# A change to a kernel

A Trainium2 kernel in raw Bass. Each change is traced through the code before it is run; then its result is given, and at the end why.

## The inputs

From the reference program:

~~~python
D_MODEL = 1024
BATCH = 1
SEQ = 256
DEPTH = 2
GRID_W = 64
CTX_LEN = 256
N_EVEN = (DEPTH + 1) // 2
N_ODD = DEPTH // 2
D_FF = 4 * D_MODEL
N_MOD = 6
EPS = 1e-6
F32 = jnp.float32
MLA_HEADS = 8
MLA_NOPE = 64
MLA_ROPE = 32
MLA_V = 64
MLA_QK = MLA_NOPE + MLA_ROPE
MLA_Q_RANK = 3 * D_MODEL // 8
MLA_KV_RANK = D_MODEL // 4
ROPE_THETA = 10000.0
Q_BLOCK = 128
GLA_HEADS = 4
GLA_DK = 64
GLA_DV = 128
GLA_GATE_RANK = 16
GLA_GATE_NORM = 16.0
GLA_CHUNK = 64
GDN_HEADS = 8
GDN_DK = 64
GDN_DV = 128
GDN_CONV = 3
GDN_CHUNK = 64
EVEN_SPLITS = (MLA_Q_RANK, MLA_KV_RANK, MLA_ROPE,
               GLA_HEADS * GLA_DK, GLA_HEADS * GLA_DK, GLA_HEADS * GLA_DV, GLA_HEADS * GLA_DV,
               2 * GLA_GATE_RANK)
EVEN_IN = 2240
MIX_WIDTH = MLA_HEADS * MLA_V + GLA_HEADS * GLA_DV
GDN_QKV = 2 * GDN_HEADS * GDN_DK + GDN_HEADS * GDN_DV
ODD_SPLITS = (GDN_QKV, GDN_HEADS * GDN_DV, 2 * GDN_HEADS, 2 * GDN_HEADS)
ODD_IN = 3104
GDN_WIDTH = GDN_HEADS * GDN_DV
HEAD_DIM = 64
def setup_inputs(seed=0):
    out = dict(first_inputs(seed))
    for name, value in second_inputs(seed + 1).items():
        if name != "x":
            out[name + "_2"] = value
    return out
def setup_inputs(seed=0):
    import zlib
    import numpy as np
    out = dict(_drawn_inputs(seed))
    spreads = {}
    factors = {'mla_q_norm': 8.0,
     'mla_kv_norm': 6.1,
     'gla_gate_bias': 5.291,
     'gla_o_norm': 4.798,
     'gdn_o_norm': 3.016,
     'mem_norm_2': 4.318,
     'b_gate_r_2': 42.192,
     'b_gate_i_2': 8.0,
     'sinks_2': 11.147,
     'norm_kv_2': 8.0}
    for name, (base, spread) in spreads.items():
        noise = np.random.default_rng([zlib.crc32(name.encode()), seed]).standard_normal(out[name].shape)
        drawn = base * np.exp(spread * noise) if base else spread * noise
        out[name] = jnp.asarray(drawn.astype(out[name].dtype))
    for name, factor in factors.items():
        out[name] = (out[name] * factor).astype(out[name].dtype)
    return out
~~~

## The kernel

This version passes the check below. Parts that the changes do not touch are left out, as marked.

~~~python
import numpy as np
import concourse.bass as bass
from concourse import mybir
from contextlib import ExitStack
F32 = mybir.dt.float32
F32R = mybir.dt.float32r
ALU = mybir.AluOpType
ACT = mybir.ActivationFunctionType
AX = mybir.AxisListType
P = 128
D = 1024
KB = D // P
LAT = 256
CTX = 256
T = LAT + CTX
TB = T // P
# ... lines 17 to 20 left out
MH, NOPE, ROPE, MV = 8, 64, 32, 64
# ... lines 22 to 25 left out
GFB = GH * GDK // P
C = 64
NCH = T // C
# ... lines 29 to 35 left out
NH, NDK, NDV = 8, 64, 128
QKB = NH * NDK // P
VB = NH * NDV // P
O_G = 2 * NH * NDK + NH * NDV
O_AB = O_G + NH * NDV
# ... lines 41 to 47 left out
SQH, SKH = 12, 4
# ... lines 49 to 53 left out
AHEAD = 4
TILE = KB * P
UNITS = 12
# ... lines 57 to 60 left out
        self.sem = ctx.enter_context(nc.semaphore(name))
        self.total = 0
    def take(self, n=1):
        base = self.total
# ... lines 65 to 71 left out
    same = (i[:, None] // C) == (i[None, :] // C)
# ... lines 73 to 101 left out
    half = HD // 8
# ... lines 103 to 122 left out
    at, out = 0, {}
# ... lines 124 to 137 left out
def two_block_kernel(nc, d, out):
    ctx = ExitStack()
    with ctx:
# ... lines 141 to 156 left out
        tmp = sb("tmp", [P, 2, T])
# ... lines 158 to 166 left out
        bank = [ctx.enter_context(nc.psum_tensor(f"bank{i}", [P, 512], F32)) for i in range(8)]
# ... lines 168 to 171 left out
        def vector(name):
            at, n = VCOL[name]
            return vec[:, at:at + n]
        ident, ones, ones_half = table("ident"), table("ones"), table("ones_half")
        upto = table("upto").rearrange("p (z i) -> p z i", z=2)
# ... lines 177 to 194 left out
        block_done = sig("block_done")
        evac_act, evac_dve = sig("evac_act"), sig("evac_dve")
# ... lines 197 to 200 left out
        def link(eng, ins):
            chain.total += 1
            ins.then_inc(chain.sem, 1)
            eng.wait_ge(chain.sem, chain.total)
        class Tiles:
            count = 0
            every = []
            def __init__(self, n, source, kb=KB, cols=P):
                self.n, self.source, self.kb, self.cols, self.body = n, source, kb, cols, None
                self.first = Tiles.count
                Tiles.count += n
                Tiles.every.append(self)
            def landing(self, t):
                return ring[:, (self.first + t) % RAW, 0:self.kb * self.cols].rearrange("p (k c) -> p k c", k=self.kb)
            def parts(self, t):
                s, c = (self.first + t) % AHEAD, self.cols
                return tuple((lambda k, x=x: x[:, s, k * c:(k + 1) * c]) for x in (w_hi, w_lo))
            def stationary(self, t):
                s, c = (self.first + t) % AHEAD, self.cols
                return tuple((lambda k, x=x: x[:, s, k * c:k * c + P]) for x in (w_hi, w_lo))
            def two(self, t):
                s = (self.first + t) % AHEAD
                assert s % 2 == 0
                return tuple((lambda k, x=x: x[:, s:s + 2, k * P:(k + 1) * P]) for x in (w_hi, w_lo))
            def wait(self, pe, t, body=None):
                g = self.first + t
                pe.wait_ge(lo_done[g % AHEAD].sem, after(g // AHEAD + 1, body, 1 / AHEAD))
            def done(self, t, block=UNITS - 1):
                return UNITS * (self.first + t) + block + 1
# ... lines 230 to 235 left out
        def split_hi(act, g, body=None):
            if body is None and g >= Tiles.count:
                return
            act.wait_ge(here[g % RAW].sem, after(16 * (g // RAW + 1), body, 16 / RAW))
            if g >= AHEAD:
                act.wait_ge(block_done.sem, after(UNITS * (g - AHEAD + 1), body, UNITS))
            nc.scalar.activation(w_hi[:, g % AHEAD, :], ring[:, g % RAW, :], ACT.Copy).then_inc(hi_done[g % AHEAD].sem, 1)
        def split_lo(dve, g, body=None):
            if body is None and g >= Tiles.count:
                return
            dve.wait_ge(hi_done[g % AHEAD].sem, after(g // AHEAD + 1, body, 1 / AHEAD))
            nc.vector.tensor_tensor(w_lo[:, g % AHEAD, :], ring[:, g % RAW, :], w_hi[:, g % AHEAD, :].bitcast(F32),
                                    ALU.subtract).then_inc(lo_done[g % AHEAD].sem, 1)
# ... lines 249 to 251 left out
        def cols_of(w, c0, n, kb=KB):
            return w[0:kb * P, c0:c0 + n].rearrange("(k p) c -> p k c", p=P)
# ... lines 254 to 260 left out
            def bank(self, n):
                return bank[self.first + n % self.banks]
# ... lines 263 to 269 left out
        def product(pe, dst, lhs, rhs, nk, start=True, stop=True, before=None):
# ... lines 271 to 275 left out
        def split_product(pe, dst, lhs, rhs, nk, start=True, stop=True, before=None):
            for k in range(nk):
                if before is not None:
                    before(k)
                pe.matmul(dst, lhs[0](k), rhs[0](k), start=start and k == 0, stop=False)
                pe.matmul(dst, lhs[0](k), rhs[1](k), start=False, stop=False)
                last = pe.matmul(dst, lhs[1](k), rhs[0](k), start=False, stop=stop and k == nk - 1)
            return last
        def split_products(pe, dsts, lhss, rhs, nk, ready):
            for k in range(nk):
                ready(k)
                last = [split_product(pe, dst, tuple((lambda _, x=x: x(k)) for x in lhs), tuple((lambda _, x=x: x(k)) for x in rhs),
                                      1, start=k == 0, stop=k == nk - 1) for dst, lhs in zip(dsts, lhss)]
            return last
        class Operand:
# ... lines 291 to 295 left out
            def act(self, act, k):
                nc.scalar.activation(self.view(x_hi, k), self.source(k), ACT.Copy).then_inc(xh_done.sem, 1)
# ... lines 298 to 301 left out
            def ready(self, pe, k):
                pe.wait_ge(xl_done.sem, self.base_lo + k + 1)
        def split_x(width, start=0):
            return tuple((lambda k, x=x: x[:, k, start:start + width]) for x in (x_hi, x_lo))
        class Norm:
# ... lines 307 to 310 left out
            def act_squares(self, act, ready=None):
                for k in range(0, self.nk, 2):
                    if ready is not None:
                        ready(act, k)
                    nc.scalar.activation(self.sq(k), self.src(k), ACT.Square).then_inc(sq_act.sem, 1)
            def dve_squares(self, dve, ready=None):
                for k in range(1, self.nk, 2):
                    if ready is not None:
                        ready(dve, k)
                    nc.vector.tensor_tensor(self.sq(k), self.src(k), self.src(k), ALU.mult).then_inc(sq_dve.sem, 1)
            def pe_sums(self, pe):
                for k in range(self.nk):
# ... lines 323 to 326 left out
                    last = pe.matmul(BSUM[:, 0:self.w], ones, self.sq(k), start=k == 0, stop=k == self.nk - 1)
                last.then_inc(sums_done.sem, 1)
            def act_root(self, act):
                act.wait_ge(sums_done.sem, self.sum + 1)
                nc.scalar.activation(rstd[:, 0:self.w], BSUM[:, 0:self.w], ACT.Ln, scale=1.0 / self.n,
                                     bias=eps_col).then_inc(root_done.sem, 1)
                act.wait_ge(root_done.sem, self.root + 1)
                nc.scalar.activation(rstd[:, 0:self.w], rstd[:, 0:self.w], ACT.Exp, scale=-0.5)\
# ... lines 335 to 340 stand in the diff
            def __init__(self, layer, which, width):
                self.l, self.which, self.w = layer, which, width
                self.parts = 2 if width == T else 1
                self.norm = Norm(lambda k: h[:, k, 0:width], lambda k: a[:, k, 0:width], KB, width, D)
                self.scaled, self.hi, self.lo = scaled.take(KB), xh_done.take(KB), xl_done.take(KB)
            def halves(self, k):
                for z in range(self.parts):
                    yield slice(z * LAT, (z + 1) * LAT), z, mod[:, self.l, 3 * self.which * KB + k, z:z + 1]
            def dve(self, dve):
                dve.wait_ge(gains_done.sem, 2 * self.l + self.which + 1)
                self.norm.wait(dve)
# ... lines 352 to 371 left out
            def ready(self, pe, k):
                pe.wait_ge(xl_done.sem, self.lo + k + 1)
# ... lines 374 to 376 left out
        def act_silu_c(act):
# ... lines 378 to 380 left out
            nc.scalar.activation(c_split[:, :], vec[:, 0:KB * 4 + P], ACT.Copy).then_inc(c_parts.sem, 1)
            act.wait_ge(silu_done.sem, 1)
            act.wait_ge(c_parts.sem, 1)
            nc.scalar.activation(c_view[:, :, 0:2], silu_c[:, :, :], ACT.Copy).then_inc(c_parts.sem, 1)
# ... lines 385 to 391 left out
        class Ada:
# ... lines 393 to 396 left out
            def pe_rows(self, pe, t):
                if t == 0:
                    pe.wait_ge(silu_done.sem, 2)
                self.tiles.wait(pe, 2 * t)
                self.tiles.wait(pe, 2 * t + 1)
# ... lines 402 to 408 left out
                ins.then_inc(block_done.sem, 2 * UNITS)
            def pe_turn(self, pe, t):
                pe.wait_ge(evac_act.sem, self.lin.base + t + 1)
# ... lines 412 to 487 left out
        def dve_ada(dve, turned, layer, j0, n):
            dve.wait_ge(ada_turned.sem, turned)
            bias = vector("ada_b").rearrange("p (l j) -> p l j", l=2)[:, layer, j0:j0 + n]
# ... lines 491 to 524 left out
        def pe_even_in(pe):
# ... lines 526 to 531 left out
            for n, (t, c0, m, (dst, i)) in enumerate(even_blocks):
                if n < 2:
                    continue
                t, done, inc, last = even_sync(n)
# ... lines 536 to 548 left out
        def act_even_in(act):
            for n, (t, c0, m, (dst, i)) in enumerate(even_blocks):
                t, done, inc, last = even_sync(n)
# ... lines 552 to 584 left out
        cv.at = 2 * HIDDEN
# ... lines 586 to 630 left out
        def act_mla_project(act):
# ... lines 632 to 634 left out
            for n in range(MH + TB):
                act.wait_ge(mla_mm.sem, MH + n + 1)
                src, dst = (kv_lin.bank(n)[0:NOPE, :], kT[0:NOPE, n, :]) if n < MH else (kv_lin.bank(n)[:, :], vt[:, n - MH, :])
# ... lines 638 to 668 left out
            def wait(self, eng, s, u):
                if u >= 0:
                    eng.wait_ge(s.sem, self.b[s.sem] + u + 1)
# ... lines 672 to 783 left out
            def ready(pe, i):
                hd = i * P // LAT
                if i % (LAT // P) == 0 and hd < MH:
                    pe.wait_ge(rope_done.sem, 2 + hd // 2)
                    pe.wait_ge(copied.sem, hd + 1)
                if i == 0:
                    pe.wait_ge(evac_act.sem, kv_lin.base + MH + TB)
                if i == 1:
                    pe.wait_ge(rope_done.sem, 3)
# ... lines 793 to 812 left out
        cg.at = even_at
        decay = cg(2 * GFB, T)
        qdec, kinv, kend = cg(2 * GFB, T), cg(2 * GFB, T), cg(2 * GFB, T)
        ktok = cg(2 * GFB, TB, P)
# ... lines 817 to 828 left out
        def half(x):
            return slice(x * C, (x + 1) * C)
# ... lines 831 to 933 left out
        def dve_gla(dve):
# ... lines 935 to 948 left out
            for q in range(2 * GFB):
                z = q // GFB
                for hh in range(2):
# ... lines 952 to 954 left out
                    src = bank[6 + hh][:, :].rearrange("p (t i) -> p t i", t=TB)
# ... lines 956 to 961 left out
            for q in range(2 * GFB):
                z, f = q // GFB, q % GFB
                dve.wait_ge(G["updates"], q + 1)
                for n in range(NCH - 1):
                    c = ORDER[z][n]
                    add = bank[c % 2 + 6 * (q % 2)][:, (c // 2) * P:(c // 2 + 1) * P]
# ... lines 968 to 984 left out
        class Projection:
# ... lines 986 to 995 left out
            def done(self, n):
                return n * (UNITS * self.per) + UNITS * (self.tiles.first + self.per)
# ... lines 998 to 1036 left out
        def whole(kb=KB):
# ... lines 1038 to 1053 left out
        class Mlp:
# ... lines 1055 to 1077 left out
            def act(self, act):
                for up, down, res, base in self.parts:
                    def empty(i, n, b):
# ... lines 1081 to 1083 left out
                        nc.scalar.activation(tmp[:, u, 0:self.w], up.lin.bank(u)[:, 0:self.w], ACT.Relu).then_inc(relus.sem, 1)
# ... lines 1085 to 1109 left out
        def squares_ready(total):
            def wait(eng, k):
                if k < 2:
                    eng.wait_ge(evac_dve.sem, total)
            return wait
        def pe_rest0(pe):
            pe.wait_ge(G["roots"], GH)
# ... lines 1117 to 1139 left out
        n3 = Modulated(1, 0, T)
        co = Carve()
        qf, kf = co(QKB, LAT), co(QKB, T)
        vtok, ktk = co(TB, NH * NDV), co(TB, NH * NDK)
        sg = co(VB, LAT)
        ab, la, beta = co(TB, 4 * NH), co(TB, 2 * NH), co(TB, 2 * NH)
        gsum, eg, kef, betaw = co(TB, 2 * NH), co(TB, 2 * NH), co(TB, 2 * NH), co(TB, 2 * NH)
        gend = co(NCH, 2, NH // 2)
        gsm = co(TB, 2 * NH)
        vf = co(2, T)
        co.at -= 2 * T
        BT, BA = co(2, NH, C), co(2, NH, C)
        qdc = co(2, NH // 2, P)
        first_state = co(2, NH // 2, NDV)
        BX, BXT, BY, BC = (co(2, NH, P) for _ in range(4))
        kends = BA
        def state(i, z, hp, rows=slice(0, P)):
            if i % 3 == 0:
                return first_state[rows, z, hp, :]
            if i % 3 == 1:
                return tmp[rows, z, hp * P:(hp + 1) * P]
            return mix[rows, 2 * z + hp // 2, LAT + (hp % 2) * P:LAT + (hp % 2 + 1) * P]
        def WT(z, c):
            return mix[:, 4 + 2 * z + c, LAT:T].rearrange("p (h i) -> p h i", h=NH // 2)
# ... lines 1164 to 1174 stand in the diff
        OS["mixed"] = odd_mixed.sem
        sg_lin = Linear(evac_act, VB)
        def odd_width(n):
            return LAT if n < QKB or n >= NB_CONV else T
        def odd_dst(n):
            if n < QKB:
                return qf[:, n, :]
            return kf[:, n - QKB, :] if n < 2 * QKB else vf[:, n % 2, :]
        def odd_done(n):
            return odd_tiles.done(n)
        def pe_odd_in(pe):
            def turn(n):
                j = n - 2 * QKB
                pe.wait_ge(OS["silu"], n + 1)
                if j >= 2:
                    pe.wait_ge(OS["vals"], j - 1)
# ... lines 1191 to 1202 stand in the diff
                width = odd_width(n)
# ... lines 1204 to 1246 stand in the diff
            return vector("gdn_conv_w").rearrange("p (t n) -> p t n", t=3)[:, tap, n:n + 1]
        def act_odd_in(act):
            def silu(n):
                act.wait_ge(OS["mixed"], n + 1)
                nc.scalar.activation(odd_dst(n), odd_dst(n), ACT.Silu).then_inc(OS["silu"], 1)
            def vals(j):
# ... lines 1253 to 1258 stand in the diff
                if n >= 2 * QKB + 2:
                    vals(n - 2 * QKB - 2)
                act.wait_ge(block_done.sem, odd_done(n))
                if n >= 2 * QKB + 2:
                    act.wait_ge(OS["turned"], n - 2 * QKB - 1)
# ... lines 1264 to 1302 stand in the diff
                x = odd_lin.bank(n)[:, 0:width].rearrange("p (s t) -> p s t", t=LAT)
                y = odd_dst(n).rearrange("p (s t) -> p s t", t=LAT)
                link(dve, nc.vector.scalar_tensor_tensor(out=y[:, :, 1:], in0=x[:, :, 0:LAT - 1], scalar=conv_w(0, n),
                                                         in1=y[:, :, 1:], op0=ALU.mult, op1=ALU.add))
# ... lines 1307 to 1346 stand in the diff
        TBS = ((2, 3), (3, 2), (0, 1), (1, 0))
        LEVELS = 5
        levels = table("levels").rearrange("p (z l c) -> p z l c", z=2, l=LEVELS)
        pairs = table("pairs").rearrange("p (z c) -> p z c", z=2)
        strict = table("strict").rearrange("p (z c) -> p z c", z=2)
        upto64 = table("upto64").rearrange("p (z c) -> p z c", z=2)
        eye64 = table("eye64")
        def heads(m):
            return m.rearrange("p (o c) -> p o c", o=1).broadcast_to((P, NH, C))
        def per_head(m, n=C):
            return m.rearrange("p (h o) -> p h o", o=1).broadcast_to((P, NH, n))
# ... lines 1358 to 1364 left out
        def pe_pair(pe, p):
            lat = p >= 2
            us = [(z, 2 * p + z) for z in range(2)]
            if p == 0:
                pe.wait_ge(gdn_tables.sem, 16)
                pe.wait_ge(OS["cumsd"], 2)
                pe.wait_ge(OS["ktok"], QKB)
# ... lines 1372 to 1474 left out
            if lat:
# ... lines 1476 to 1478 left out
                for b in range(4):
                    par, h2 = b // 2, b % 2
# ... lines 1481 to 1498 left out
        def act_pair(act, p):
            lat = p >= 2
            us = [(z, 2 * p + z) for z in range(2)]
            for z, u in us:
                if lat:
# ... lines 1504 to 1506 left out
                    for par in range(2):
                        for hq in range(2):
                            src = gview(z, hq).rearrange("p (h r) i -> p h r i", r=2)[half(par), :, par, :]
# ... lines 1510 to 1539 left out
        def dve_pair(dve, p):
# ... lines 1541 to 1619 left out
            for st in range(2):
# ... lines 1621 to 1632 left out
                for z, u in us:
# ... lines 1634 to 1642 left out
                    for hp in range(4):
                        add = zb(z, 2)[:, hp * P:(hp + 1) * P]
# ... lines 1645 to 1652 left out
            if lat:
                for b in range(4):
                    par, h2 = b // 2, b % 2
                    dve.wait_ge(N["o"], 4 * (p - 2) + b + 1)
                    for z in range(2):
                        t = slice(TBS[p][z] * P, (TBS[p][z] + 1) * P)
                        dst = mix[:, :, t].rearrange("p (h r) t -> p h r t", r=2)[:, 2 * h2:2 * h2 + 2, par, :]
                        src = obank(b)[:, :].rearrange("p (h z t) -> p h z t", h=2, z=2)[:, :, z, :]
# ... lines 1661 to 1677 left out
        def pool_pair(pool, p):
            lat = p >= 2
            us = [(z, 2 * p + z) for z in range(2)]
            if p == 0:
                pool.wait_ge(gdn_tables.sem, 16)
                pool.wait_ge(evac_act.sem, sg_lin.base + VB)
                pool.wait_ge(OS["cums"], 1)
                pool.wait_ge(OS["cumsd"], 2)
# ... lines 1686 to 1688 left out
            for z, u in us:
                if p >= 1:
                    pool.wait_ge(N["u"], u - 1)
                nc.gpsimd.tensor_tensor(beta_below(z), heads(strict[:, z, :]),
                                        per_head(beta[:, TBS[p][z], z * NH:(z + 1) * NH]), ALU.mult).then_inc(N["eb"], 1)
# ... lines 1694 to 1703 left out
            for z, u in us:
                tb = TBS[p][z]
                pool.wait_ge(OS["ge"], 3)
                pool.wait_ge(N["xb"], u + 1)
                pool.wait_ge(N["at"], u + 1)
                nc.gpsimd.tensor_tensor(kends[:, z], ktk[:, tb, :].rearrange("p (h c) -> p h c", h=NH),
                                        per_head(kef[:, tb, z * NH:(z + 1) * NH]), ALU.mult).then_inc(N["kend"], 1)
        OT = {n: sig("odd_out_" + n).sem for n in ("squares", "sums", "roots", "merged")}
        osq, oroot = a[:, 0:4, :], a[:, 4:8, :]
        def obuf(x, i):
            return x[:, i, :]
        def two_heads(i):
            return mix[:, 2 * i:2 * i + 2, 0:LAT]
        def as_heads(x):
            return x.rearrange("p (h t) -> p h t", h=2)
        def pe_odd_out(pe):
            for i in range(4):
# ... lines 1721 to 1726 stand in the diff
            for i in range(4):
                act.wait_ge(OT["sums"], 4 if i >= 2 else i + 1)
                nc.scalar.activation(obuf(oroot, i), bank[i][:, :], ACT.Ln, scale=1.0 / NDV, bias=eps_col)\
                    .then_inc(OT["roots"], 1)
            for i in range(4):
# ... lines 1732 to 1737 stand in the diff
                                                         in1=as_heads(obuf(oroot, i)), op0=ALU.mult, op1=ALU.mult))
                nc.vector.tensor_tensor(two_heads(i), two_heads(i), sg[:, 2 * i:2 * i + 2, :], ALU.mult)\
                    .then_inc(OT["merged"], 1)
        odd_x = Operand(lambda k: mix[:, k, 0:LAT], KB, slice(0, LAT))
        odd_out = Projection(lambda n, r: dyn(d["gdn_w_out"][0], n * P), whole(), KB, LAT, split_x(LAT), evac_dve)
        odd_res = Residual(odd_out, 1, 0)
        mlp1 = Mlp(1, LAT)
        final = Norm(lambda k: h[:, k, 0:LAT], lambda k: a[:, k, 0:LAT], KB, LAT, D)
        def pe_layer1(pe):
            n3.norm.pe_sums(pe)
# ... lines 1748 to 1773 left out
        def dve_layer1(dve):
# ... lines 1775 to 1787 left out
            final.wait(dve)
# ... lines 1789 to 1800 left out
        ca.at = F2B * LAT
# ... lines 1802 to 1805 left out
        ca.at = HIDDEN
# ... lines 1807 to 1814 left out
        B = {n: sig("b2_" + n) for n in b2_names}
# ... lines 1816 to 1839 left out
            def ready(self, pe, k):
                self.x.ready(pe, k)
# ... lines 1842 to 1868 left out
            def ready(self, eng, k):
                eng.wait_ge(B["post"].sem, self.base + k + 1)
        class Blocks:
# ... lines 1872 to 1898 left out
            def done(self, n):
                m = len(self.blocks)
                return self.tiles.done(n) if n < m else self.tiles.done(m, 0 if n + 1 < self.n else 2 * UNITS - 1)
# ... lines 1902 to 1986 left out
        for hd in range(SQH):
            kv, par = hd // (SQH // SKH), hd % 2
# ... lines 1989 to 2049 left out
        def act_second(act):
# ... lines 2051 to 2054 left out
            for n in range(LB):
                act.wait_ge(block_done.sem, in_a.done(n))
                nc.scalar.activation(xc[:, n, :], in_a.lin.bank(n)[:, 0:LAT], ACT.Identity, scale=cw[:, 3, n:n + 1],
                                     bias=vector("conv_b_2")[:, n:n + 1]).then_inc(B["scaled"].sem, 1)
# ... lines 2059 to 2072 left out
            for j, (dst, name) in enumerate(((gr, "b_gate_r_2"), (gi, "b_gate_i_2"))):
                for n in range(LB):
                    act.wait_ge(B["gate_mm"].sem, LB * j + n + 1)
                    nc.scalar.activation(dst[:, n, :], gate_lin.bank(LB * j + n)[:, 0:LAT], ACT.Sigmoid,
                                         bias=vector(name)[:, n:n + 1]).then_inc(evac_act.sem, 1)
# ... lines 2078 to 2111 left out
        def dve_second(dve):
# ... lines 2113 to 2141 left out
            dve.wait_ge(evac_act.sem, gate_lin.base + 2 * LB)
# ... lines 2143 to 2173 left out
        def sp_end(sp):
            for k in range(0, KB, 4):
                sp.wait_ge(B["post"].sem, ffn_b.post.base + k + 4)
                sp.dma_start(out[:, k:k + 4, :], h[:, k:k + 4, 0:LAT]).then_inc(stored.sem, 16)
            sp.wait_ge(stored.sem, 32)
        stored = sig("stored")
        def sp_tiles(sp, g):
            def load(t, source, loop=None):
# ... lines 2182 to 2185 left out
                if at >= RAW:
                    sp.wait_ge(lo_done[(at - RAW) % AHEAD].sem, after((at - RAW) // AHEAD + 1, loop, 1 / AHEAD))
                sp.dma_start(dst, source).then_inc(here[at % RAW].sem, 16)
            if g.body is None:
                for t in range(g.n):
                    if g is ada_a_tiles and t == RAW:
                        sp.dma_start(h[:, :, :], d["xt"]).then_inc(loaded.sem, 16)
                        sp.dma_start(tab[:, 0:TURN_AT + TURN_SIZES[0]], d["tab"]).then_inc(loaded.sem, 16)
                    load(t, g.source(t))
            else:
                with sp.Fori(0, g.n // g.body) as i:
# ... lines 2197 to 2201 left out
            if k < 2:
                eng.wait_ge(loaded.sem, 16 * SMALL)
        block = ctx.enter_context(nc.Block())
        @block.sync
        def _(sp):
            sp.dma_start(vec[:, :], d["vec"]).then_inc(vec_here.sem, 16)
            for group in Tiles.every:
# ... lines 2209 to 2215 stand in the diff
                    sp.wait_ge(scaled.sem, n3.scaled + KB)
                    sp.dma_start(h[:, :, LAT:T], d["memt"]).then_inc(B["mem"].sem, 16)
                    sp.wait_ge(N["oc"], 8)
                    sp.dma_start(turn(2), d["tab2"]).then_inc(B["mem"].sem, 16)
                    for z, name in enumerate(("w_gate_r_2", "w_gate_i_2")):
                        sp.dma_start(w_gates[z], d[name][0].rearrange("h i j -> i h j")).then_inc(B["gate_w"].sem, 16)
                sp_tiles(sp, group)
            sp_end(sp)
        @block.gpsimd
        def _(pool):
# ... lines 2226 to 2229 left out
        def _(act):
            act_silu_c(act)
            for g in range(AHEAD):
                split_hi(act, g)
# ... lines 2234 to 2247 left out
        def _(dve):
# ... lines 2249 to 2254 left out
            norm_q.dve_squares(dve, lambda e, k: e.wait_ge(evac_act.sem, even_lin.base + 5))
# ... lines 2256 to 2263 left out
        def _(pe):
# ... lines 2265 to 2282 left out
def laid_out(inputs):
# ... lines 2284 to 2305 left out
    up, bias = np.asarray(inputs["gla_gate_up"])[0], np.asarray(inputs["gla_gate_bias"])[0]
    at = TCOL["mla_rope"][0]
# ... lines 2308 to 2323 left out
~~~

## The check

Each version is built for the chip and then run in the instruction-level simulator with its race detector on. The run must end, and the outputs must be finite and agree with the reference within bounds. A version can fail by a data race, a semaphore race, a deadlock, NaN or inf, wrong values, a read of memory that it has not written, or a refusal by the build. The simulator fills memory that was never written with NaN and refuses most reads of bytes that still belong to an earlier tile.

## Change 1, to the kernel above

~~~diff
--- before.py
+++ after.py
@@ -335,6 +335,8 @@
                     .then_inc(rstd_done.sem, 1)
             def wait(self, eng):
                 eng.wait_ge(rstd_done.sem, self.rstd + 1)
+        def root_table():
+            nc.scalar.preload_act_table_set("natural_log_exp_and_others")
         scaled = sig("scaled")
         eps_col = vec[:, NVEC - 1:NVEC]
         class Modulated:
@@ -1164,11 +1166,12 @@
         U = a[:, 0:4, :].rearrange("p k t -> p (k t)").rearrange("p (z h v) -> p z h v", z=2, h=NH)
         QKT = a[:, 4:8, :].rearrange("p k t -> p (k t)").rearrange("p (z h i) -> p z h i", z=2, h=NH)
         odd_names = ("gates_in", "scaled", "silu", "turned", "vals", "sq", "sums", "logs", "roots", "normed", "kturn", "ktok",
-                     "sp", "gates", "cums", "cumsd", "ge")
+                     "sp", "gates", "cums", "cumsd", "ge", "ab_rows", "ab_turned", "gate_silu")
         OS = {n: sig("odd_" + n).sem for n in odd_names}
         w_odd = d["gdn_w_in"][0]
+        AB_KB = KB // 2
+        ab_tiles = Tiles(2, lambda t: cols_of(w_odd[t * AB_KB * P:(t + 1) * AB_KB * P, :], O_AB, 4 * NH, kb=AB_KB), AB_KB, 4 * NH)
         odd_tiles = Tiles(O_AB // P, lambda t: cols_of(w_odd, P * t, P))
-        ab_tiles = Tiles(2, lambda t: cols_of(w_odd, O_AB + 2 * NH * t, 2 * NH), KB, 2 * NH)
         NB_CONV = 2 * QKB + VB
         odd_mixed = sig("odd_mixed")
         odd_lin = Linear(odd_mixed, NB_CONV)
@@ -1191,12 +1194,58 @@
                 for tb in range(TB):
                     ins = pe.transpose(bank[2 + j % 2][:, tb * P:(tb + 1) * P], vf[:, n % 2, tb * P:(tb + 1) * P], ident)
                 ins.then_inc(OS["turned"], 1)
+            def add_up(i):
+                n = NORM_ORDER[i]
+                pe.wait_ge(OS["sq"], i + 1)
+                if i == 0:
+                    pe.wait_ge(OS["cumsd"], 1)
+                if i == 2:
+                    pe.wait_ge(OS["vals"], VB)
+                if i >= 4:
+                    pe.wait_ge(OS["logs"], i - 3)
+                pe.matmul(sum_bank(i)[:, 0:odd_width(n)], ones_half, odd_sq(n), start=True, stop=True).then_inc(OS["sums"], 1)
+            def key_turn(f):
+                pe.wait_ge(OS["normed"], f + 1)
+                if f >= 2:
+                    pe.wait_ge(OS["ktok"], f - 1)
+                for tb in range(TB):
+                    ins = pe.transpose(bank[6 + f % 2][:, tb * P:(tb + 1) * P], kf[:, f, tb * P:(tb + 1) * P], ident)
+                ins.then_inc(OS["kturn"], 1)
+            def ab_turn():
+                pe.wait_ge(OS["ab_rows"], 1)
+                for tb in range(TB):
+                    ins = pe.transpose(bank[7][:, tb * 32:(tb + 1) * 32], ab_rows[:, tb * P:(tb + 1) * P], ident[0:32, 0:32])
+                ins.then_inc(OS["ab_turned"], 1)
+            def cumulate():
+                pe.wait_ge(OS["gates"], 1)
+                for tb in range(TB):
+                    for z in range(2):
+                        pe.matmul(bank[7][:, tb * 16 + z * NH:tb * 16 + (z + 1) * NH], upto[:, z, :],
+                                  la[:, tb, z * NH:(z + 1) * NH], start=True, stop=True)
+                    pe.matmul(bank[7][:, 64 + tb * 16:64 + (tb + 1) * 16], ones_half, la[:, tb, :], start=True, stop=True)
+                for c in range(NCH):
+                    at = (c // 2) * 16
+                    ins = pe.matmul(bank[(6, 4)[c % 2]][:, at:at + 16], ones[half(c % 2), :], la[half(c % 2), c // 2, :],
+                                    start=True, stop=True)
+                ins.then_inc(OS["cums"], 1)
+            for n in range(2):
+                ab_tiles.wait(pe, n)
             for n in range(2):
                 odd_tiles.wait(pe, n)
                 odd_lin.free(pe, n)
-            for ins in split_products(pe, [odd_lin.bank(n)[:, 0:odd_width(n)] for n in range(2)],
-                                      [odd_tiles.parts(n) for n in range(2)], split_x(LAT), KB, lambda k: n3.ready(pe, k)):
-                ins.then_inc(block_done.sem, UNITS)
+            for k in range(KB):
+                n3.ready(pe, k)
+                w, x = ab_tiles.stationary(k // AB_KB), split_x(T)
+                ins = split_product(pe, bank[6][:, :], [lambda _, w=w[i]: w(k % AB_KB) for i in range(2)],
+                                    [lambda _, x=x[i]: x(k) for i in range(2)], 1, start=k == 0, stop=k == KB - 1)
+                if k % AB_KB == AB_KB - 1:
+                    ins.then_inc(block_done.sem, UNITS)
+                for n in range(2):
+                    w, x = odd_tiles.parts(n), split_x(odd_width(n))
+                    ins = split_product(pe, odd_lin.bank(n)[:, 0:odd_width(n)], [lambda _, w=w[i]: w(k) for i in range(2)],
+                                        [lambda _, x=x[i]: x(k) for i in range(2)], 1, start=k == 0, stop=k == KB - 1)
+                    if k == KB - 1:
+                        ins.then_inc(block_done.sem, UNITS)
             for n in range(2, NB_CONV + VB):
                 lin, i = (odd_lin, n) if n < NB_CONV else (sg_lin, n - NB_CONV)
                 odd_tiles.wait(pe, n)
@@ -1204,43 +1253,20 @@
                 lin.free(pe, i)
                 split_product(pe, lin.bank(i)[:, 0:width], odd_tiles.parts(n), split_x(width), KB)\
                     .then_inc(block_done.sem, UNITS)
+                if n == 3:
+                    ab_turn()
+                if n == 8:
+                    cumulate()
                 if 2 * QKB < n <= NB_CONV:
                     turn(n - 1)
-            for z in range(2):
-                ab_tiles.wait(pe, z)
-                for tb in range(TB):
-                    ins = split_product(pe, bank[6][:, tb * 32 + z * 16:tb * 32 + (z + 1) * 16], split_x(P, tb * P),
-                                        ab_tiles.parts(z), KB)
-                ins.then_inc(block_done.sem, UNITS)
-            for n in range(2 * QKB):
-                pe.wait_ge(OS["sq"], n + 1)
-                if n == 0:
-                    pe.wait_ge(OS["vals"], VB)
-                if n >= 4:
-                    pe.wait_ge(OS["logs"], n - 3)
-                width = odd_width(n)
-                pe.matmul(bank[(2, 3, 4, 5)[n % 4]][:, 0:width], ones_half, odd_sq(n), start=True, stop=True)\
-                    .then_inc(OS["sums"], 1)
-            pe.wait_ge(OS["gates"], 1)
-            pe.wait_ge(evac_act.sem, sg_lin.base + VB)
-            for tb in range(TB):
-                for z in range(2):
-                    pe.matmul(bank[7][:, tb * 16 + z * NH:tb * 16 + (z + 1) * NH], upto[:, z, :], la[:, tb, z * NH:(z + 1) * NH],
-                              start=True, stop=True)
-                pe.matmul(bank[7][:, 64 + tb * 16:64 + (tb + 1) * 16], ones_half, la[:, tb, :], start=True, stop=True)
-            for c in range(NCH):
-                ins = pe.matmul(bank[c % 2][:, (c // 2) * 16:(c // 2 + 1) * 16], ones[half(c % 2), :], la[half(c % 2), c // 2, :],
-                                start=True, stop=True)
-            ins.then_inc(OS["cums"], 1)
-            for f in range(QKB):
-                pe.wait_ge(OS["normed"], QKB + f + 1)
-                if f == 0:
-                    pe.wait_ge(OS["logs"], 2 * QKB)
-                if f >= 2:
-                    pe.wait_ge(OS["ktok"], f - 1)
-                for tb in range(TB):
-                    ins = pe.transpose(bank[2 + f % 2][:, tb * P:(tb + 1) * P], kf[:, f, tb * P:(tb + 1) * P], ident)
-                ins.then_inc(OS["kturn"], 1)
+                if n >= NB_CONV:
+                    add_up(i)
+                if i >= 4 and n >= NB_CONV:
+                    key_turn(i - 4)
+        NORM_ORDER = list(range(QKB, 2 * QKB)) + list(range(QKB))
+        ab_rows = tmp[0:32, 0, :]
+        def sum_bank(i):
+            return bank[(4, 5, 2, 3)[i % 4]]
         def odd_sq(n):
             return mix[:, n, 0:odd_width(n)]
         def conv_w(tap, n):
@@ -1253,6 +1279,34 @@
                 act.wait_ge(OS["turned"], j + 1)
                 nc.scalar.activation(vtok[:, :, j * P:(j + 1) * P], bank[2 + j % 2][:, :].rearrange("p (t f) -> p t f", t=TB),
                                      ACT.Copy).then_inc(OS["vals"], 1)
+            def gate_logs():
+                act.wait_ge(OS["gates_in"], 1)
+                nc.scalar.activation(gsm[:, :, :], ab[:, :, 0:16], ACT.Abs).then_inc(OS["sp"], 1)
+                act.wait_ge(OS["sp"], 1)
+                nc.scalar.activation(gsm[:, :, :], gsm[:, :, :], ACT.Exp, scale=-1.0).then_inc(OS["sp"], 1)
+                nc.scalar.activation(beta[:, :, :], ab[:, :, 16:32], ACT.Exp, scale=-1.0)
+                nc.scalar.activation(eg[:, 0, :], vector("gdn_a_log"), ACT.Exp)
+                act.wait_ge(OS["sp"], 2)
+                nc.scalar.activation(gsm[:, :, :], gsm[:, :, :], ACT.Ln, bias=1.0).then_inc(OS["sp"], 1)
+            def decays():
+                act.wait_ge(OS["cumsd"], 1)
+                nc.scalar.activation(eg[:, :, :], gsum[:, :, :], ACT.Exp).then_inc(OS["ge"], 1)
+                nc.scalar.activation(kef[:, :, :], kef[:, :, :], ACT.Exp).then_inc(OS["ge"], 1)
+                nc.scalar.activation(gend[:, :, :, :], gend[:, :, :, :], ACT.Exp).then_inc(OS["ge"], 1)
+            def root(i):
+                n = NORM_ORDER[i]
+                act.wait_ge(OS["sums"], i + 1)
+                nc.scalar.activation(odd_sq(n), sum_bank(i)[:, 0:odd_width(n)], ACT.Ln, bias=eps_col).then_inc(OS["logs"], 1)
+                act.wait_ge(OS["logs"], i + 1)
+                nc.scalar.activation(odd_sq(n), odd_sq(n), ACT.Exp, scale=-0.5).then_inc(OS["roots"], 1)
+            def key_copy(f):
+                act.wait_ge(OS["kturn"], f + 1)
+                nc.scalar.activation(ktk[:, :, f * P:(f + 1) * P], bank[6 + f % 2][:, :].rearrange("p (t f) -> p t f", t=TB),
+                                     ACT.Copy).then_inc(OS["ktok"], 1)
+            act.wait_ge(block_done.sem, ab_tiles.done(1))
+            nc.scalar.activation(ab_rows, bank[6][0:32, :], ACT.Copy).then_inc(OS["ab_rows"], 1)
+            for t in range(2):
+                split_hi(act, ab_tiles.first + t + AHEAD)
             for n in range(NB_CONV):
                 if n >= 1:
                     silu(n - 1)
@@ -1264,39 +1318,63 @@
                 nc.scalar.activation(odd_dst(n), odd_lin.bank(n)[:, 0:odd_width(n)], ACT.Copy, scale=conv_w(1, n))\
                     .then_inc(OS["scaled"], 1)
                 split_hi(act, odd_tiles.first + n + AHEAD)
+                if n == 5:
+                    root_table()
+                    gate_logs()
             silu(NB_CONV - 1)
+            root_table()
             for i in range(VB):
                 act.wait_ge(block_done.sem, odd_done(NB_CONV + i))
-                nc.scalar.activation(sg[:, i, :], sg_lin.bank(i)[:, 0:LAT], ACT.Silu).then_inc(evac_act.sem, 1)
+                nc.scalar.activation(sg[:, i, :], sg_lin.bank(i)[:, 0:LAT], ACT.Copy).then_inc(evac_act.sem, 1)
                 split_hi(act, odd_tiles.first + NB_CONV + i + AHEAD)
                 if i < 2:
                     vals(VB - 2 + i)
-            for z in range(2):
-                split_hi(act, ab_tiles.first + z + AHEAD)
-            act.wait_ge(OS["gates_in"], 1)
-            nc.scalar.activation(gsm[:, :, :], ab[:, :, 0:16], ACT.Abs).then_inc(OS["sp"], 1)
-            act.wait_ge(OS["sp"], 1)
-            nc.scalar.activation(gsm[:, :, :], gsm[:, :, :], ACT.Exp, scale=-1.0).then_inc(OS["sp"], 1)
-            nc.scalar.activation(beta[:, :, :], ab[:, :, 16:32], ACT.Exp, scale=-1.0)
-            nc.scalar.activation(eg[:, 0, :], vector("gdn_a_log"), ACT.Exp)
-            act.wait_ge(OS["sp"], 2)
-            nc.scalar.activation(gsm[:, :, :], gsm[:, :, :], ACT.Ln, bias=1.0).then_inc(OS["sp"], 1)
-            for n in range(2 * QKB):
-                act.wait_ge(OS["sums"], n + 1)
-                nc.scalar.activation(odd_sq(n), bank[(2, 3, 4, 5)[n % 4]][:, 0:odd_width(n)], ACT.Ln, bias=eps_col)\
-                    .then_inc(OS["logs"], 1)
-            for n in range(2 * QKB):
-                act.wait_ge(OS["logs"], n + 1)
-                nc.scalar.activation(odd_sq(n), odd_sq(n), ACT.Exp, scale=-0.5).then_inc(OS["roots"], 1)
-            act.wait_ge(OS["cumsd"], 1)
-            nc.scalar.activation(eg[:, :, :], gsum[:, :, :], ACT.Exp).then_inc(OS["ge"], 1)
-            nc.scalar.activation(kef[:, :, :], kef[:, :, :], ACT.Exp).then_inc(OS["ge"], 1)
-            nc.scalar.activation(gend[:, :, :, :], gend[:, :, :, :], ACT.Exp).then_inc(OS["ge"], 1)
-            for f in range(QKB):
-                act.wait_ge(OS["kturn"], f + 1)
-                nc.scalar.activation(ktk[:, :, f * P:(f + 1) * P], bank[2 + f % 2][:, :].rearrange("p (t f) -> p t f", t=TB),
-                                     ACT.Copy).then_inc(OS["ktok"], 1)
+                if i == 0:
+                    decays()
+                else:
+                    root(i - 1)
+                if i >= 5:
+                    key_copy(i - 5)
+            root(VB - 1)
+            key_copy(QKB - 1)
         def dve_odd_in(dve):
+            def square(i):
+                n = NORM_ORDER[i]
+                dve.wait_ge(OS["silu"], n + 1)
+                nc.vector.tensor_tensor(odd_sq(n), odd_dst(n), odd_dst(n), ALU.mult).then_inc(OS["sq"], 1)
+            def normed(i):
+                n = NORM_ORDER[i]
+                dve.wait_ge(OS["roots"], i + 1)
+                nc.vector.scalar_tensor_tensor(out=odd_dst(n), in0=odd_dst(n), scalar=NDK ** -0.5 if n < QKB else 1.0,
+                                               in1=odd_sq(n), op0=ALU.mult, op1=ALU.mult).then_inc(OS["normed"], 1)
+            def gates_in():
+                dve.wait_ge(OS["ab_turned"], 1)
+                link(dve, nc.vector.tensor_copy(ab[:, :, :], bank[7][:, 0:128].rearrange("p (t c) -> p t c", t=TB)))
+                bias = vector("gdn_dt_bias").rearrange("p (o c) -> p o c", o=1).broadcast_to((P, TB, 16))
+                nc.vector.tensor_tensor(ab[:, :, 0:16], ab[:, :, 0:16], bias, ALU.add).then_inc(OS["gates_in"], 1)
+                dve.wait_ge(OS["gates_in"], 1)
+                nc.vector.tensor_scalar(la[:, :, :], ab[:, :, 0:16], 0.0, None, ALU.max)
+            def gates():
+                dve.wait_ge(OS["sp"], 3)
+                link(dve, nc.vector.tensor_tensor(la[:, :, :], la[:, :, :], gsm[:, :, :], ALU.add))
+                link(dve, nc.vector.tensor_tensor(la[:, :, :], la[:, :, :], eg[:, 0:1, :].broadcast_to((P, TB, 16)), ALU.mult))
+                nc.vector.tensor_scalar(la[:, :, :], la[:, :, :], -1.0, None, ALU.mult).then_inc(OS["gates"], 1)
+                link(dve, nc.vector.tensor_scalar(beta[:, :, :], beta[:, :, :], 1.0, None, ALU.add))
+                nc.vector.reciprocal(beta[:, :, :], beta[:, :, :])
+            def sums():
+                dve.wait_ge(OS["cums"], 1)
+                link(dve, nc.vector.tensor_copy(gsum[:, :, :].rearrange("p t c -> p (t c)"), bank[7][:, 0:64]))
+                nc.vector.tensor_tensor(kef[:, :, :].rearrange("p t c -> p (t c)"), bank[7][:, 64:128],
+                                        gsum[:, :, :].rearrange("p t c -> p (t c)"), ALU.subtract)
+                for cp in range(2):
+                    for par in range(2):
+                        src = bank[(6, 4)[cp]][half(par), 0:64].rearrange("p (c x) -> p c x", c=TB)
+                        src = src.rearrange("p c (z h r) -> p c z h r", z=2, r=2)[:, :, :, :, par]
+                        dst = gend[half(par), :, :, :].rearrange("p (c r) z h -> p c r z h", r=2)[:, :, cp]
+                        ins = nc.vector.tensor_copy(dst, src)
+                ins.then_inc(OS["cumsd"], 1)
+            for t in range(2):
+                split_lo(dve, ab_tiles.first + t + AHEAD)
             for n in range(NB_CONV):
                 dve.wait_ge(OS["scaled"], n + 1)
                 width = odd_width(n)
@@ -1307,40 +1385,22 @@
                 nc.vector.scalar_tensor_tensor(out=y[:, :, 0:LAT - 1], in0=x[:, :, 1:], scalar=conv_w(2, n),
                                                in1=y[:, :, 0:LAT - 1], op0=ALU.mult, op1=ALU.add).then_inc(OS["mixed"], 1)
                 split_lo(dve, odd_tiles.first + n + AHEAD)
-            for i in range(VB + 2):
-                split_lo(dve, odd_tiles.first + NB_CONV + i + AHEAD)
-            for n in range(2 * QKB):
-                dve.wait_ge(OS["silu"], n + 1)
-                nc.vector.tensor_tensor(odd_sq(n), odd_dst(n), odd_dst(n), ALU.mult).then_inc(OS["sq"], 1)
-            dve.wait_ge(block_done.sem, ab_tiles.done(1))
-            link(dve, nc.vector.tensor_copy(ab[:, :, :], bank[6][:, 0:128].rearrange("p (t c) -> p t c", t=TB)))
-            bias = vector("gdn_dt_bias").rearrange("p (o c) -> p o c", o=1).broadcast_to((P, TB, 16))
-            nc.vector.tensor_tensor(ab[:, :, 0:16], ab[:, :, 0:16], bias, ALU.add).then_inc(OS["gates_in"], 1)
-            dve.wait_ge(OS["gates_in"], 1)
-            link(dve, nc.vector.tensor_scalar(la[:, :, :], ab[:, :, 0:16], 0.0, None, ALU.max))
-            dve.wait_ge(OS["sp"], 3)
-            link(dve, nc.vector.tensor_tensor(la[:, :, :], la[:, :, :], gsm[:, :, :], ALU.add))
-            link(dve, nc.vector.tensor_tensor(la[:, :, :], la[:, :, :], eg[:, 0:1, :].broadcast_to((P, TB, 16)), ALU.mult))
-            nc.vector.tensor_scalar(la[:, :, :], la[:, :, :], -1.0, None, ALU.mult).then_inc(OS["gates"], 1)
-            link(dve, nc.vector.tensor_scalar(beta[:, :, :], beta[:, :, :], 1.0, None, ALU.add))
-            link(dve, nc.vector.reciprocal(beta[:, :, :], beta[:, :, :]))
-            for n in range(2 * QKB):
-                dve.wait_ge(OS["roots"], n + 1)
-                nc.vector.scalar_tensor_tensor(out=odd_dst(n), in0=odd_dst(n), scalar=NDK ** -0.5 if n < QKB else 1.0,
-                                               in1=odd_sq(n), op0=ALU.mult, op1=ALU.mult).then_inc(OS["normed"], 1)
-            dve.wait_ge(OS["cums"], 1)
-            link(dve, nc.vector.tensor_copy(gsum[:, :, :].rearrange("p t c -> p (t c)"), bank[7][:, 0:64]))
-            nc.vector.tensor_tensor(kef[:, :, :].rearrange("p t c -> p (t c)"), bank[7][:, 64:128],
-                                    gsum[:, :, :].rearrange("p t c -> p (t c)"), ALU.subtract)
-            for cp in range(2):
-                for par in range(2):
-                    src = bank[cp][half(par), 0:64].rearrange("p (c x) -> p c x", c=TB)
-                    src = src.rearrange("p c (z h r) -> p c z h r", z=2, r=2)[:, :, :, :, par]
-                    dst = gend[half(par), :, :, :].rearrange("p (c r) z h -> p c r z h", r=2)[:, :, cp]
-                    ins = nc.vector.tensor_copy(dst, src)
-            ins.then_inc(OS["cumsd"], 1)
+                if n == 4:
+                    gates_in()
+                if n == 6:
+                    gates()
+                if n == 10:
+                    sums()
+                if n >= 2 * QKB:
+                    square(n - 2 * QKB)
             dve.wait_ge(OS["ge"], 1)
             nc.vector.tensor_tensor(betaw[:, :, :], beta[:, :, :], eg[:, :, :], ALU.mult).then_inc(OS["cumsd"], 1)
+            for i in range(VB):
+                split_lo(dve, odd_tiles.first + NB_CONV + i + AHEAD)
+                if i >= 2:
+                    normed(i - 2)
+            normed(VB - 2)
+            normed(VB - 1)
         pair_names = ("g", "d", "qe", "clamp", "e", "em", "kk", "aa", "xb", "at", "atc", "xtb", "qk", "qkt", "ct", "y", "yc", "zx",
                       "zt", "xs", "xts", "tts", "u", "uc", "wt", "wtc", "kend", "ws", "vn", "su", "ss", "o", "oc", "qdec", "clear", "eb")
         N = {n: sig("gdn_" + n).sem for n in pair_names}
@@ -1721,6 +1781,8 @@
                 pe.wait_ge(OT["squares"], i + 1)
                 pe.matmul(bank[i][:, :], ones, obuf(osq, i), start=True, stop=True).then_inc(OT["sums"], 1)
         def act_odd_out(act):
+            nc.scalar.activation(sg[:, :, :], sg[:, :, :], ACT.Silu).then_inc(OS["gate_silu"], 1)
+            root_table()
             act.wait_ge(N["oc"], 8)
             for i in range(4):
                 nc.scalar.activation(as_heads(obuf(osq, i)), two_heads(i), ACT.Square).then_inc(OT["squares"], 1)
@@ -1732,6 +1794,7 @@
                 act.wait_ge(OT["roots"], i + 1)
                 nc.scalar.activation(obuf(oroot, i), obuf(oroot, i), ACT.Exp, scale=-0.5).then_inc(OT["roots"], 1)
         def dve_odd_out(dve):
+            dve.wait_ge(OS["gate_silu"], 1)
             for i in range(4):
                 dve.wait_ge(OT["roots"], 4 + i + 1)
                 link(dve, nc.vector.scalar_tensor_tensor(out=two_heads(i), in0=two_heads(i), scalar=vector("gdn_o_norm"),
@@ -2209,7 +2272,7 @@
                 if group is even_tiles:
                     sp.dma_start(w_uq, cols_of(d["mla_w_uq"][0], 0, MH * MQK, kb=QB)).then_inc(mla_here.sem, 16)
                     sp.dma_start(w_ukv, cols_of(d["mla_w_ukv"][0], 0, MH * (NOPE + MV), kb=KVB)).then_inc(mla_here.sem, 16)
-                if group is odd_tiles:
+                if group is ab_tiles:
                     sp.wait_ge(G["merged"], GH)
                     sp.dma_start(turn(1), d["tab1"]).then_inc(gdn_tables.sem, 16)
                 if group is mlp1.parts[0][0].tiles:
~~~

### Trace

1. The diff in order.
   - `root_table()` is added: an ACT table preload with no tensor operand.
   - Three semaphores are added: `ab_rows`, `ab_turned`, `gate_silu`. `ab_tiles` moves ahead of `odd_tiles` and becomes two half-K tiles (kb=4, 32 columns).
   - PE: the a/b product goes into `bank[6]` beside blocks 0 and 1. `ab_turn` uses bank 7; `cumulate` uses 7, 6, 4; `add_up` uses 4, 5, 2, 3; `key_turn` uses 6, 7.
   - ACT: `ab_rows` goes to `tmp[0:32, 0, :]`; gate logs, decays, roots and key copies are interleaved; `sg` is stored raw.
   - DVE: gates, squares and normalisation are interleaved, keys first.
   - Output: Silu on `sg` runs late, behind `gate_silu`. SP: the `tab1` load is keyed to `ab_tiles`.

2. Tile numbering. Let F be `ab_tiles.first`; odd tile n is F+2+n. The total is still 26, so later groups keep their parity. PE first holds F..F+3, exactly AHEAD=4 slots, which earlier steps split as global indices. The a/b source is rows `t*512:(t+1)*512`, 32 columns, landing in `ring[..., 0:128]` as (4, 32), so sizes match. `tab1` is still requested just before tile F.

3. Does `stationary` read unwritten bytes? At k%4=3 it takes columns 96:224 of a 1024-wide slot. `split_hi` and `split_lo` write whole slots; columns 128 and up come from leftovers of earlier full tiles in the ring. Only `bank[6][0:32, :]` is read afterwards, and those rows come from the true 32 columns. The bank is 512 fp32, exactly 2 KiB.

4. Closures: `lambda _, w=w[i]: w(k % AB_KB)` binds w and is called within the same trip. k=0 starts all three groups, in banks 6, `odd_lin.bank(0)` and `odd_lin.bank(1)`. Linear's constants are not printed; the removed code used banks 0 and 1 only after the gate evacuations, so the linear banks are read as 0 and 1. Three groups in three banks cannot clear each other's bits.

5. `block_done` counts: +12 at k=3, +12 at k=7 for a/b (giving 12(F+2), `ab_tiles.done(1)`), then blocks 0 and 1 give 12(F+3) and 12(F+4), as `odd_done` expects. The Trainium skill states that matmuls complete in program order. ACT splits F+4, F+5, then `odd_tiles.first+n+4`; DVE follows. PE n=2 needs F+4, which is split before the ACT loop. No gap.

6. a/b rows. ACT copies bank 6 after `done(1)`; PE at n=3 waits `ab_rows` 1 and transposes four [32,128] pieces into bank 7 columns tb*32. Row c is weight column O_AB+c, so `ab[:, tb, c]` keeps the old layout. `tmp` was last used by stages feeding n3, and all n3 parts are ready before k=7 completes. The identity slice is 32 by 32 for 32 input partitions.

7. Gates cycle. DVE n=4 waits `ab_turned` (PE n=3, which needs only early mixes). ACT n=5 then waits `gates_in`. DVE n=6 waits sp 3, produced by ACT n=5. PE n=8 waits `gates`, produced after mix 7. DVE n=10 waits `cums` from PE n=8. Each wait points to earlier work.
   Is `la` safe without its link? `tensor_scalar(la...)` is followed by linked convolutions at n=5 and n=6 before `gates()` reads it. VectorE is a strict FIFO, and those waits on later instructions cover the write. `reciprocal(beta)` is likewise followed by the linked convolution at n=7 before `betaw` reads beta.
   `beta` and `eg[:, 0, :]` precede the Ln that raises sp to 3. `decays` rewrites `eg` only after `cumsd` 1, past DVE's linked read.

8. `cumulate` banks. Bank 7's a/b data was copied under a link before `gates`. Bank 6 was read before `ab_rows` rose. Bank 4 is not in use. The half-row matmuls alternate: rows 0-63 to bank 6, rows 64-127 to bank 4, matching `bank[(6, 4)[cp]]` in `sums`. The row-tile rule on a shared bank is kept.

9. Sums. DVE squares i=0..7 at n=8..15 for 4,5,6,7,0,1,2,3; silu up to 8 has risen before ACT scales n=8. PE n=16: `turn(15)` in bank 3, then `add_up(0)` in bank 4 after `cumsd` 1. i=1 uses bank 5. i=2 uses bank 2 and waits vals 8, so banks 2 and 3 are both evacuated. i=4 reuses bank 4 after logs 1; i=7 reuses bank 3 after logs 4.

10. Could the interleaved gate loop stall? ACT i=0: `vals(6)` needs turned 7, issued at PE n=15; `decays` needs `cumsd` 1 from DVE n=10. DVE's wait on `ge` 1 then opens. ACT i=1: `vals(7)` needs PE n=16; `root(0)` needs sums 1.
   PE n=20 needs evac 3 (ACT i=2), logs 1 and normed 1 (DVE i=2, roots 1). PE n=22 needs logs 3 (ACT i=3), normed 3 (DVE i=4) and ktok 1 (ACT i=5, whose block is 21, already issued; sums 5 came at n=20). PE n=23 needs evac 6, normed 4 and ktok 2 (ACT i=6, block 22, kturn 2). ACT i=7 needs block 23 and sums 7. The tail takes sums 8 and kturn 4; DVE's last waits are roots 7 and 8. It drains.

11. `key_turn` banks: 6 and 7 were read by `sums` before `cumsd` 1, which PE observed at i=0. Reuse at f=2, 3 waits ktok 1, 2. `NORM_ORDER` puts key f at position f, so `normed >= f+1` is the right block, and the scale tests n, not i.

12. Removed orderings. `ktok` QKB no longer implies that queries are normalised. `qf` holds only LAT columns, so it serves pairs p>=2, and DVE finishes `normed(7)` before any `dve_pair` event. `ktok` 4 does imply normed 4 (the key half of mix that `WT` reuses), root(7)'s read of bank 3, and the last gate evacuation.
    Pool's `cumsd` 2 now rises earlier. Pool still waits `evac_act` for all VB gates, and so for every projection. Where `beta_below` lives is left out. The printed `kends` write also waits `ge` 3, `xb` and `at`.

13. Late Silu. `sg` is written by ACT and transformed by ACT after all pairs, with waits on later ACT work between. DVE waits `gate_silu` 1 before merging. Ln/Exp after it get their set back through `root_table()`; the Trainium skill names `natural_log_exp_and_others` as holding both. Whether the preload call is accepted is not shown beyond the name.

14. Weighing. No fault is met on the printed lines. The riskiest new access is PE's write of bank 4 in `add_up(0)` over the chunk sums, closed by `pe.wait_ge(OS["cumsd"], 1)`. The remaining doubt is Pool's earlier start into a buffer not printed. The forecast is a pass.

Verdict before the run: it passes the check (chance of passing: 79 in 100).

### Result

The version passed the check. It also gave the right result on a Trainium2 chip.

## Why change 1 passed

A near version failed with a data race:

~~~text
PsumBankConflict: PSUM bank conflict (core 0): PE WRITE(bank6) and the earlier PE WRITE(bank6) both use PSUM bank 6, partitions 0-31, and nothing orders them: the earlier instruction is PE instruction #3943 and engine PE is only synchronized with PE instructions through #3882. PSUM collision: two Tensor Engine matmuls from different row tiles (stationary operands at SBUF partitions 0 and 64, tiling mode 64x128) write the same PSUM bank quadrant (partitions 0-127 and 0-127) without ordering. The PE array runs different row tiles of one tiling mode concurrently; on trn2 this is NRT error 1004 (PSUM_COLLISION) at 4 or more fp32 columns per matmul and silently wrong sums at 1-2 columns.
[cut]
~~~

From that version to this one:

~~~diff
--- before.py
+++ after.py
@@ -1198,4 +1198,6 @@
                 n = NORM_ORDER[i]
                 pe.wait_ge(OS["sq"], i + 1)
+                if i == 0:
+                    pe.wait_ge(OS["cumsd"], 1)
                 if i == 2:
                     pe.wait_ge(OS["vals"], VB)
@@ -1223,6 +1225,6 @@
                     pe.matmul(bank[7][:, 64 + tb * 16:64 + (tb + 1) * 16], ones_half, la[:, tb, :], start=True, stop=True)
                 for c in range(NCH):
-                    at = (c % 2) * 64 + (c // 2) * 16
-                    ins = pe.matmul(bank[6][:, at:at + 16], ones[half(c % 2), :], la[half(c % 2), c // 2, :],
+                    at = (c // 2) * 16
+                    ins = pe.matmul(bank[(6, 4)[c % 2]][:, at:at + 16], ones[half(c % 2), :], la[half(c % 2), c // 2, :],
                                     start=True, stop=True)
                 ins.then_inc(OS["cums"], 1)
@@ -1367,5 +1369,5 @@
                 for cp in range(2):
                     for par in range(2):
-                        src = bank[6][half(par), cp * 64:cp * 64 + 64].rearrange("p (c x) -> p c x", c=TB)
+                        src = bank[(6, 4)[cp]][half(par), 0:64].rearrange("p (c x) -> p c x", c=TB)
                         src = src.rearrange("p c (z h r) -> p c z h r", z=2, r=2)[:, :, :, :, par]
                         dst = gend[half(par), :, :, :].rearrange("p (c r) z h -> p c r z h", r=2)[:, :, cp]
~~~

The easiest place to break is `cumulate()`. Its chunk sums use `ones[half(c % 2), :]`, so even chunks contract over SBUF partitions 0-63 and odd chunks over 64-127: two row tiles. The rule, from the message and the Trainium skill's page on PSUM, is that different row tiles of one tiling mode must not write one bank and quadrant unordered. Disjoint columns do not help.

The near version sent all eight chunks to `bank[6]`, separated only by `at = (c % 2) * 64 + (c // 2) * 16`. Its message names bank 6 and stationary operands at partitions 0 and 64. The pair is likely two neighbouring chunk matmuls in that loop, since no line is named.

Here `bank[(6, 4)[c % 2]]` gives each row tile its own bank. Chunks sharing a bank share a row tile. The kernel before the change kept the same separation with `bank[c % 2]`.

The consumer follows: `sums()` reads `bank[(6, 4)[cp]]`. Bank 4 then gains a second use, because `add_up(0)` writes `sum_bank(0)`, which is bank 4. `pe.wait_ge(OS["cumsd"], 1)` holds that write until DVE has read the sums. A version with the bank split but without that wait was not run.

The trace in hindsight. The forecast was right. Step 8 decided it: rows 0-63 go to bank 6 and rows 64-127 to bank 4. The near run confirms that this split, or an ordering between the two row tiles, is needed. Step 14 ranked the bank 4 reuse as riskiest and named its closing wait correctly; the row-tile hazard was closed but not ranked. Step 4's banks 0 and 1, step 10's `evac` counts, step 6's last use of `tmp` and step 2's earlier splits rested on left-out lines or inference. The pass settles for this program the doubts about Pool's earlier start after `cumsd` 2 and about whether the build accepts `preload_act_table_set`.

To carry over. When matmuls whose stationary operands start at different partitions are packed into fewer PSUM banks, check that different row tiles of one tiling mode do not write one bank and quadrant without ordering, and that a newly borrowed bank is read out before its next writer.
